# A change to a kernel

A Trainium2 kernel in raw Bass for eight cores. Each change is traced through the code before it is run; then its result is given, and at the end why.

## The inputs

From the reference program:

~~~python
D_MODEL = 1024
BATCH = 1
SEQ = 1024
DEPTH = 1
N_META = 16
BLOCK_Q = 128
HEAD_DIM = 64
N_HEADS_DIFF = 8
DIFF_V_DIM = 2 * HEAD_DIM
D_QK_DIFF = 2 * N_HEADS_DIFF * HEAD_DIM
D_DIFF = N_HEADS_DIFF * DIFF_V_DIM
N_HEADS_SB = 16
D_SB = N_HEADS_SB * HEAD_DIM
D_FF = 4 * D_MODEL
ROPE_THETA = 10000.0
EPS = 1e-6
IN_SIZES = [D_QK_DIFF, D_QK_DIFF, D_DIFF, D_SB, D_SB, D_SB, D_MODEL, D_MODEL]
D_IN = sum(IN_SIZES)
kernel_name = "hybrid_diffattn_stickbreaking_gated"
_drawn_inputs = setup_inputs
def setup_inputs(seed: int = 0) -> dict:
    key = jax.random.key(seed)
    ks = jax.random.split(key, 16)
    nrm = jax.random.normal
    f32 = jnp.float32
    return {
        "x": nrm(ks[0], (BATCH, SEQ, D_MODEL), f32),
        "meta_tokens": nrm(ks[1], (N_META, D_MODEL), f32),
        "norm_mix_g": 1.0 + 0.02 * nrm(ks[2], (DEPTH, D_MODEL), f32),
        "w_in": nrm(ks[3], (DEPTH, D_MODEL, D_IN), f32) * D_MODEL ** -0.5,
        "lambda_q1": 0.1 * nrm(ks[4], (DEPTH, HEAD_DIM), f32),
        "lambda_k1": 0.1 * nrm(ks[5], (DEPTH, HEAD_DIM), f32),
        "lambda_q2": 0.1 * nrm(ks[6], (DEPTH, HEAD_DIM), f32),
        "lambda_k2": 0.1 * nrm(ks[7], (DEPTH, HEAD_DIM), f32),
        "subln_g": 1.0 + 0.02 * nrm(ks[8], (DEPTH, DIFF_V_DIM), f32),
        "w_out_a": nrm(ks[9], (DEPTH, D_DIFF, D_MODEL), f32) * D_DIFF ** -0.5,
        "w_out_b": nrm(ks[10], (DEPTH, D_SB, D_MODEL), f32) * D_SB ** -0.5,
        "w_out": nrm(ks[11], (DEPTH, D_MODEL, D_MODEL), f32) * D_MODEL ** -0.5,
        "norm_mlp_g": 1.0 + 0.02 * nrm(ks[12], (DEPTH, D_MODEL), f32),
        "w_up": nrm(ks[13], (DEPTH, D_MODEL, D_FF), f32) * D_MODEL ** -0.5,
        "w_down": nrm(ks[14], (DEPTH, D_FF, D_MODEL), f32) * D_FF ** -0.5,
        "norm_final_g": 1.0 + 0.02 * nrm(ks[15], (D_MODEL,), f32),
    }
def setup_inputs(seed=0):
    import zlib
    import numpy as np
    out = dict(_drawn_inputs(seed))
    spreads = {}
    factors = {'norm_mix_g': 3.14,
     'lambda_k1': 4.285,
     'lambda_q2': 4.548,
     'subln_g': 18.262,
     'norm_mlp_g': 10.147,
     'norm_final_g': 22.929}
    for name, (base, spread) in spreads.items():
        noise = np.random.default_rng([zlib.crc32(name.encode()), seed]).standard_normal(out[name].shape)
        drawn = base * np.exp(spread * noise) if base else spread * noise
        out[name] = __import__('jax').numpy.asarray(drawn.astype(out[name].dtype))
    for name, factor in factors.items():
        out[name] = (out[name] * factor).astype(out[name].dtype)
    return out
~~~

## The kernel

This version passes the check below. Parts that the changes do not touch are left out, as marked.

~~~python
from contextlib import ExitStack
import itertools
import math
import numpy as np
import concourse.bass as bass
from concourse import mybir
F32 = mybir.dt.float32
F32R = mybir.dt.float32r
ALU = mybir.AluOpType
ACT = mybir.ActivationFunctionType
AXX = mybir.AxisListType.X
CORES = 8
P = 128
BANK = 512
# ... lines 15 to 20 stand in the diff
HD = 64
UNITS = 8
D_FF = 4 * D
EPS = 1e-6
LAM_INIT = 0.8 - 0.6 * math.exp(-0.3 * 0)
SCALE = 1.0 / math.sqrt(HD)
NEG = -1.0e30
ROPE_THETA = 10000.0
K_CHUNKS = [(0, 352), (352, 344), (696, 344)]
KEY_TILES = SEQ // P + 1
TILE_GROUP = 3
GROUPS = KEY_TILES // TILE_GROUP
SLOT = KT * P
UNIT_SLOTS = 6
S_Q, S_KA, S_KB, S_V = 0, 2, 3, 4
GATE_PRODUCTS = 2 * D // BANK
GATE_SLOTS = 4
FIRST_GATE = UNITS * UNIT_SLOTS
N_SLOTS = FIRST_GATE + GATE_PRODUCTS * GATE_SLOTS
RAW, RING = 3, 4
GATE_RAW = RAW + 2
# ... lines 42 to 46 left out
P_Q, P_KA, P_KB, P_V, PRODUCTS = 0, 1, 4, 7, 16
WIDE = 4 * BANK
RAW2, RING2 = 8, 4
HEADS = ("A0", "A1", "B0", "B1")
SCORE_BUF = {"A0": 0, "A1": 1, "B0": 2, "B1": 1}
REST_BUF = {"B0": 3, "B1": 4}
TURN_BUF = {"A": 0, "B0": 2, "B1": 1}
# ... lines 54 to 108 left out
        for kind, what, g in items:
            yield UNITS, (n, 1), kind, UNITS - 1, what, g
ITEMS = list(pe_items())
TURN_NO = {(w, x, g): n for n, (_, _, k, w, x, g) in enumerate([i for i in ITEMS if i[2] == "turn"])}
PROB_NO = {k: n for n, k in enumerate([k for k in TURN_NO if k[1] != "q"])}
# ... lines 114 to 119 left out
def words(ap):
    return ap.bitcast(F32)
class Scratch:
# ... lines 123 to 131 left out
    def sb(self, name, shape, dt=F32):
        return self.ctx.enter_context(self.nc.sbuf_tensor(name, shape, dt))
    def sem(self, name):
        self.used.append(self.nc.alloc_semaphore(name))
        return self.used[-1]
    def sems(self, name, n):
        return [self.sem(f"{name}{i}") for i in range(n)]
def stage_attend(nc, ps, a, hn_hi, hn_lo, outs, o_ssum, o_gain, cos, sin, ident, wide_raw, wide_loaded):
    with Scratch(nc) as s:
# ... lines 141 to 148 left out
        at = s.sb("at", [P, 2, 2, TILE_GROUP * P], F32R)
# ... lines 150 to 162 left out
        mean_eps, rooted = s.sem("mean_eps"), s.sem("rooted")
        scaled, n_turned = s.sem("scaled"), s.sem("n_turned")
        n_hi_done, n_lo_done = s.sem("n_hi_done"), s.sem("n_lo_done")
        ident_zeroed, ident_made, zeroed = s.sem("ident_zeroed"), s.sem("ident_made"), s.sem("zeroed")
        tables, q_tables, lam_loaded = s.sem("tables"), s.sem("q_tables"), s.sem("lam_loaded")
        lam_step, lam_exp = s.sem("lam_step"), s.sem("lam_exp")
        w_loaded = s.sems("w_loaded", GATE_RAW)
        w_hi_done, w_lo_done, w_used = s.sem("w_hi_done"), s.sem("w_lo_done"), s.sem("w_used")
        q_done, ka_done, kb_done, v_done = s.sem("q_done"), s.sem("ka_done"), s.sem("kb_done"), s.sem("v_done")
        q_copied, ka_copied = s.sem("q_copied"), s.sem("ka_copied")
        q_step, q_roped = s.sem("q_step"), s.sem("q_roped")
        swapped = s.sems("swapped", 2)
        sin_done, cos_done, ka_added = s.sem("sin_done"), s.sem("cos_done"), s.sem("ka_added")
# ... lines 176 to 181 stand in the diff
        turned, t_hi_done, t_lo_done = s.sem("turned"), s.sem("t_hi_done"), s.sem("t_lo_done")
        valued, o_parted, o_summed, o_squared = s.sem("valued"), s.sem("o_parted"), s.sem("o_summed"), s.sem("o_squared")
        b_folded, b_shifted, b_summed = s.sem("b_folded"), s.sem("b_shifted"), s.sem("b_summed")
        gate_done, gate_copied = s.sem("gate_done"), s.sem("gate_copied")
        S_BANKS, T_BANK, O_BANK = (4, 5, 6), 3, 7
        N_BANKS = ((6, 7), (4, 5))
        norm_tiles = ["meta"] + list(range(SEQ // P)) + ["q"]
        x_bufs = [mask[:, 0:D], att[:, 0, 0:D], att[:, 1, 0:D], att[:, 2, 0:D], att[:, 3, 0:D], outs[:, 0, :], outs[:, 1, :],
# ... lines 190 to 195 stand in the diff
            t = norm_tiles[n]
            c0, m = norm_place(t)
            return ((hq_hi, hq_lo) if t == "q" else (hn_hi, hn_lo))[low][:, half * 4:half * 4 + 4, c0:c0 + m]
        def product_no(u, p):
            return PRODUCT_NO[u, p]
        def slot_no(u, i):
            return UNIT_SLOTS * u + (i if u else FIRST_SLOTS[i])
        def raw(n):
            at, before = (n % RAW, 0) if n < FIRST_GATE else ((n - FIRST_GATE) % GATE_RAW, FIRST_GATE)
# ... lines 205 to 207 left out
        def slot_used(n):
# ... lines 209 to 214 left out
            return {S_Q: (w_used, 2 * u + 1 if u else 2), S_Q + 1: (q_done, u + 1), S_KA: (ka_done, 3 * u + 3), S_KB: (kb_done, 3 * u + 3),
                    S_V: (w_used, 2 * u + 2 if u else 1), S_V + 1: (v_done, KEY_TILES * (u + 1))}[i]
        def head_a(x):
# ... lines 218 to 223 stand in the diff
            return w_lo[:, slot % RING, k * n:(k + 1) * n]
        with nc.Block() as block:
            @block.sync
            def _(sp):
                def load_x(n):
                    t = norm_tiles[n]
                    src = a["x_rows"] if t == "q" else a["meta_tokens"] if t == "meta" else a["x"][t * P:(t + 1) * P, :]
                    sp.dma_start(x_bufs[n][0:norm_place(t)[1], :], src).then_inc(x_loaded[n], 16)
                def load_w(n):
                    if n >= N_SLOTS:
                        return
                    if n == FIRST_GATE + RAW:
                        sp.wait_ge(ka_lo_done, 3 * UNITS)
# ... lines 237 to 264 left out
                for u in range(UNITS):
                    first = UNIT_SLOTS * u
# ... lines 267 to 280 left out
            def _(pe):
                def turn_tokens(n):
                    m = norm_place(norm_tiles[n])[1]
                    pe.wait_ge(scaled, n + 1)
                    for half in range(2):
                        if n >= 2:
                            pe.wait_ge(n_lo_done, 2 * (n - 2) + half + 1)
                        for x in range(4):
                            kt = half * 4 + x
                            mm = pe.transpose(ps[:, N_BANKS[n % 2][half], x * P:x * P + m],
                                              x_bufs[n][0:m, kt * P:(kt + 1) * P], ident[0:m, 0:m])
                        mm.then_inc(n_turned, 1)
                def wait_bank(u, p):
                    no = product_no(u, p) - 3
# ... lines 295 to 307 left out
                def queries(u, half):
                    out = ps[:, product_no(u, P_Q) % 3, 0:2 * P]
                    slot = slot_no(u, S_Q) + half
                    pe.wait_ge(w_lo_done, slot + 1)
                    for k in range(4 * half, 4 * half + 4):
# ... lines 313 to 315 left out
                        mm = pe.matmul(out, x_hi, hi(slot, k % 4, 2 * P), start=False, stop=(k == KT - 1))
                    mm.then_inc(q_done if half else w_used, 1)
                def gate_slot(n):
# ... lines 319 to 321 left out
                    out, slot = ps[:, product_no(UNITS, g) % 3, :], FIRST_GATE + n
                    pe.wait_ge(w_lo_done, slot + 1)
                    for j in range(2):
# ... lines 325 to 328 left out
                        mm = pe.matmul(out, x_hi, hi(slot, j, BANK), start=False, stop=(k == KT - 1))
                    mm.then_inc(gate_done if i == GATE_SLOTS - 1 else w_used, 1)
                def keys(u, b, c, half):
                    k0, n = K_CHUNKS[c]
                    slot = slot_no(u, (S_KA, S_KB)[b])
                    out = ps[:, product_no(u, (P_KA, P_KB)[b] + c) % 3, 0:n]
                    if c == 0:
                        pe.wait_ge(w_lo_done, slot + 1)
                    for k in range(4 * half, 4 * half + 4):
                        x_hi, x_lo = hn_hi[:, k, k0:k0 + n], hn_lo[:, k, k0:k0 + n]
                        pe.matmul(out, lo(slot, k, P), x_hi, start=(k == 0), stop=False)
                        pe.matmul(out, hi(slot, k, P), x_lo, start=False, stop=False)
                        mm = pe.matmul(out, hi(slot, k, P), x_hi, start=False, stop=(k == KT - 1))
                    if half:
# ... lines 343 to 353 stand in the diff
                        mm = pe.matmul(out, x_hi, hi(slot, k % 4, 2 * P), start=False, stop=(k == KT - 1))
                    if half:
                        mm.then_inc(v_done, 1)
                    elif t == KEY_TILES - 1:
                        mm.then_inc(w_used, 1)
# ... lines 359 to 373 left out
                def scores(u, head):
                    b, h = HEADS.index(head) // 2, HEADS.index(head) % 2
                    no = len(HEADS) * u + HEADS.index(head)
# ... lines 377 to 389 left out
                def turn(u, what, g):
                    no = TURN_NO[u, what, g]
                    if no:
                        pe.wait_ge(t_lo_done, no)
                    if what == "q":
                        pe.wait_ge(q_roped, u + 1)
                        for n in range(len(HEADS)):
                            mm = pe.transpose(ps[:, T_BANK, n * P:(n + 1) * P], q_twice[:, n, :, :].rearrange("p x c -> p (x c)"), ident[:, :])
# ... lines 398 to 403 left out
                    for x in range(TILE_GROUP):
                        k0 = key_col(g * TILE_GROUP + x)
                        mm = pe.transpose(ps[:, T_BANK, x * P:(x + 1) * P], att[:, TURN_BUF[what], k0:k0 + P], ident[:, :])
                    mm.then_inc(turned, 1)
                def weigh(u, what, g):
# ... lines 409 to 417 left out
                    for x in range(TILE_GROUP):
                        t, q = g * TILE_GROUP + x, slice(x * P, (x + 1) * P)
                        if what == "A":
                            out, val = ps[:, O_BANK, 0:2 * P], v[:, t, 0:2, :, :].rearrange("p h x c -> p (h x c)")
                            pe.matmul(out, at[:, ring, 1, q], val, start=(t == 0), stop=False)
                            mm = pe.matmul(out, at[:, ring, 0, q], val, start=False, stop=(t == KEY_TILES - 1))
# ... lines 424 to 440 left out
                for u in range(UNITS + 1):
                    for p, half in itertools.product(range(PRODUCTS if u else P_V), range(2)):
# ... lines 443 to 446 left out
                        while item is not None and item[:2] == (u, (p, half)):
                            _, _, kind, unit, what, g = item
# ... lines 449 to 456 left out
            def _(act):
# ... lines 458 to 499 left out
                def keys_a_high(u, c):
# ... lines 501 to 504 left out
                    act.activation(k_stack[0][0][0:HD, k0:k0 + n], rope[0:HD, j % 2, 0:n], ACT.Copy)
                    act.activation(k_stack[0][1][HD:P, k0:k0 + n], rope[HD:P, j % 2, 0:n], ACT.Copy).then_inc(ka_hi_done, 1)
                def keys_b_high(u, c):
                    j, (k0, n) = 3 * u + c, K_CHUNKS[c]
                    act.wait_ge(kb_done, j + 1)
                    if u:
                        act.wait_ge(scored, 3 * len(HEADS) * u)
# ... lines 512 to 525 stand in the diff
                    if what == "q":
                        if u:
                            act.wait_ge(scored, 3 * len(HEADS) * u)
                        act.activation(qt_hi[:, :], ps[:, T_BANK, :], ACT.Copy).then_inc(t_hi_done, 1)
                        return
                    no = PROB_NO[u, what, g]
                    if no >= 2:
                        act.wait_ge(valued, no - 1)
                    act.activation(at[:, no % 2, 0, :], ps[:, T_BANK, 0:TILE_GROUP * P], ACT.Copy).then_inc(t_hi_done, 1)
# ... lines 535 to 546 left out
                def shift_b(u, h):
                    whole, low = fold_place(h)
                    act.wait_ge(b_folded, 2 * u + h + 1)
                    if u:
                        act.wait_ge(b_summed, 2 * (u - 1) + h + 1)
                    act.activation(low, whole[HD:P, :], ACT.Copy).then_inc(b_shifted, 1)
                def out_part(u):
                    act.wait_ge(b_folded, 2 * u + 2)
                    act.wait_ge(q_roped, min(u + 2, UNITS))
                    if u:
                        act.wait_ge(o_summed, u)
                    act.activation(o_part[:, 0, :].rearrange("p (h c) -> p h c", c=HD), head_a(1), ACT.Copy, scale=z_inv[:, 0:1]).then_inc(o_parted, 1)
# ... lines 559 to 574 left out
                for n in range(len(norm_tiles)):
                    tokens_high(n)
                    for slot in SPLITS_BEHIND.get(n, ()):
                        split(slot)
                    if n + 2 < len(norm_tiles):
                        square(n + 2)
                    if n >= 2:
                        values_high(0, n - 2)
                values_high(0, KEY_TILES - 1)
# ... lines 584 to 589 stand in the diff
                copy_keys(0, 1)
                keys_a_high(0, 0)
                split(slot_no(1, S_Q))
# ... lines 593 to 624 left out
                split(slot_no(2, S_Q))
                turned_high(0, "B0", 2)
# ... lines 627 to 632 stand in the diff
                split(slot_no(2, S_Q + 1))
                values_high(1, 2)
                out_part(0)
                shift_b(0, 1)
# ... lines 637 to 640 left out
                for u in range(2, UNITS):
                    w, first = u - 1, UNIT_SLOTS * u
# ... lines 643 to 656 left out
                    split(first + UNIT_SLOTS)
# ... lines 658 to 662 left out
                    shift_b(w, 0)
                    turned_high(w, "B1", 1)
# ... lines 665 to 674 stand in the diff
                    out_square(w)
                    values_phase(u)
                w, first = UNITS - 1, FIRST_GATE
                turned_high(w, "A", 2)
                split(first + 2)
                split(first + 3)
                for n in range(N_SLOTS - FIRST_GATE):
                    for kind, what, group in GATE_ITEMS.get(n, []):
                        if kind == "turn":
# ... lines 684 to 695 left out
            def _(dve):
                def scale(n):
# ... lines 698 to 717 left out
                def add_sin(u, c):
# ... lines 719 to 721 left out
                    dve.tensor_tensor(rope[:, j % 2, 0:n], rope[:, j % 2, 0:n], rope[:, 2 + j % 2, 0:n], ALU.add).then_inc(ka_added, 1)
                def stack_low(b, src, k0, n):
                    for h in range(2):
                        own, other = slice(h * HD, (h + 1) * HD), slice((1 - h) * HD, (2 - h) * HD)
                        stack = k_stack[b][h]
                        last = dve.tensor_tensor(stack[other, k0:k0 + n], src[own, :], stack[own, k0:k0 + n], ALU.subtract)
                    return last
                def keys_a_low(u, c):
                    j, (k0, n) = 3 * u + c, K_CHUNKS[c]
                    dve.wait_ge(ka_hi_done, j + 1)
                    stack_low(0, rope[:, j % 2, 0:n], k0, n).then_inc(ka_lo_done, 1)
                def keys_b_low(u, c):
# ... lines 734 to 743 stand in the diff
                    if what == "q":
                        dve.tensor_tensor(qt_lo[:, :], ps[:, T_BANK, :], qt_hi[:, :], ALU.subtract).then_inc(t_lo_done, 1)
                        return
                    ring = PROB_NO[u, what, g] % 2
                    dve.tensor_tensor(at[:, ring, 1, :], ps[:, T_BANK, 0:TILE_GROUP * P], at[:, ring, 0, :], ALU.subtract).then_inc(t_lo_done, 1)
                def add_mask(u, head):
                    no, strict = len(HEADS) * u + HEADS.index(head), int(head[0] == "B")
# ... lines 751 to 776 left out
                def scan(u, head):
                    no = 2 * u + (0 if head == "B0" else 1)
# ... lines 779 to 785 left out
                def fold_b(u, h):
                    whole, _ = fold_place(h)
                    dve.wait_ge(valued, VALUE_NO[u, f"B{h}", GROUPS - 1] + 1)
                    if u:
                        dve.wait_ge(b_shifted, 2 * (u - 1) + h + 1)
                        dve.wait_ge(b_summed, 2 * (u - 1) + h + 1)
                    dve.tensor_reduce(whole, ps[:, O_BANK, 2 * P:4 * P].rearrange("p (x c) -> p c x", x=2), AXX, ALU.add).then_inc(b_folded, 1)
# ... lines 793 to 810 left out
                    turned_low(u, "A", 1)
                    values_low(u, 8)
# ... lines 813 to 818 stand in the diff
                    if n:
                        tokens_low(n - 1)
                        for slot in SPLITS_BEHIND.get(n - 1, ()):
                            split(slot)
# ... lines 823 to 825 left out
                for t in (KEY_TILES - 2, KEY_TILES - 1):
# ... lines 827 to 888 left out
                split(slot_no(2, S_Q))
                turned_low(0, "B0", 2)
# ... lines 891 to 896 stand in the diff
                turned_low(0, "B1", 2)
                values_low(1, 1)
                row_max(1, 0)
                split(slot_no(2, S_Q + 1))
                fold_b(0, 1)
# ... lines 902 to 904 left out
                for u in range(2, UNITS):
                    w, first = u - 1, UNIT_SLOTS * u
# ... lines 907 to 916 left out
                    split(first + S_V + 1)
# ... lines 918 to 920 left out
                    add_sin(u, 1)
                    split(first + UNIT_SLOTS)
# ... lines 923 to 932 stand in the diff
                    keys_b_low(u, 2)
# ... lines 934 to 943 stand in the diff
                w, first = UNITS - 1, FIRST_GATE
                turned_low(w, "A", 2)
                split(first + 2)
                split(first + 3)
                for n in range(N_SLOTS - FIRST_GATE):
                    if n == 7:
                        fold_b(w, 0)
                    for kind, what, group in GATE_ITEMS.get(n, []):
                        if kind == "turn":
# ... lines 953 to 964 left out
            def _(pool):
                def rstd(n):
# ... lines 967 to 1017 left out
def stage_finish(nc, ps, a, outs, o_ssum, o_gain, gates, ident, wide_raw, w_loaded, out, stored):
    FC = D_FF // BANK
    def halves(x, g):
        return [("half", x, g, 0), ("half", x, g, 1)]
# ... lines 1022 to 1034 stand in the diff
    product_no = {t[:2]: n for n, t in enumerate([t for t in using if t[0] != "dn" and t[2] == 0])}
    N = len(using)
    ROWS_OF = {"ub": "ob", "ua": "oa", "wo": "m", "up": "hm"}
    T_BANKS, D_BANKS = (4, 5), (6, 7)
    with Scratch(nc) as s:
        w_hi, w_lo = s.sb("f_hi", [P, RING2, WIDE], F32R), s.sb("f_lo", [P, RING2, WIDE], F32R)
        x_rows, gain, last_gain = s.sb("f_x", [P, D]), s.sb("f_gain", [P, D]), s.sb("f_last_gain", [P, D])
        o_mean, o_root, o_rstd = s.sb("f_o_mean", [P, UNITS]), s.sb("f_o_root", [P, UNITS]), s.sb("f_o_rstd", [P, UNITS])
        merged = s.sb("f_merged", [P, D])
        y = merged
        ssum, rstd = s.sb("f_ssum", [P, 2]), s.sb("f_rstd", [P, 2])
        relu, r = s.sb("f_relu", [P, 2, BANK]), s.sb("f_r", [P, 2, BANK])
        gated = r[:, 0, :]
        wide = {x: [s.sb(f"f_{x}t{i}", [P, n * P], F32R) for i in range(2)] for x, n in (("oa", KT), ("ob", KT), ("r", KT))}
        wide["m"], wide["hm"] = wide["ob"], wide["oa"]
        w_hi_done, w_lo_done, w_used = s.sem("f_w_hi_done"), s.sem("f_w_lo_done"), s.sem("f_w_used")
        x_loaded, gains_loaded = s.sem("f_x_loaded"), s.sem("f_gains_loaded")
        o_meaned, o_rooted, o_inverted = s.sem("f_o_meaned"), s.sem("f_o_rooted"), s.sem("f_o_inverted")
        o_normed = s.sem("f_o_normed")
        ob_hi_done, ob_lo_done = s.sem("f_ob_hi_done"), s.sem("f_ob_lo_done")
        turned, hi_done, lo_done = s.sem("f_turned"), s.sem("f_hi_done"), s.sem("f_lo_done")
        done, emptied = s.sem("f_done"), s.sem("f_emptied")
        merged_done, added, relued = s.sem("f_merged_done"), s.sem("f_added"), s.sem("f_relued")
        squared, meaned, rooted, inverted, normed = (s.sem("f_squared"), s.sem("f_meaned"), s.sem("f_rooted"),
                                                     s.sem("f_inverted"), s.sem("f_normed"))
        source = {"oa": outs[:, 0, :], "m": merged[:, :], "hm": y[:, :]}
        slot_used, count = [], 0
        def splits_behind(at):
            if at + 1 < len(steps) and steps[at + 1][0] == "turn":
                return []
# ... lines 1065 to 1075 stand in the diff
            return w_lo[:, n % RING2, :]
        def split_done(n):
            return w_lo_done, n + 1
        def turned_rows(x, g, i):
            c = g % 2 * BANK
            return wide[x][i][:, c:c + BANK]
        with nc.Block() as block:
            @block.sync
            def _(sp):
                def load_w(n):
                    sp.wait_ge(*split_done(n - RAW2))
                    sp.dma_start(wide_raw(n), a["w_rows"][n]).then_inc(w_loaded[n % RAW2], 16)
                sp.dma_start(x_rows[:, :], a["x_rows"]).then_inc(x_loaded, 16)
                sp.dma_start(gain[:, :], a["norm_mlp_g"].broadcast_to([P, D])).then_inc(gains_loaded, 16)
                sp.dma_start(last_gain[:, :], a["norm_final_g"].broadcast_to([P, D])).then_inc(gains_loaded, 16)
                for n in range(RAW2, N):
# ... lines 1092 to 1098 stand in the diff
            def _(pe):
                def turn(x, g):
                    no = turn_no[x, g]
                    if no >= 2:
                        pe.wait_ge(lo_done, no - 1)
                    if x == "oa":
                        pe.wait_ge(o_normed, 1)
# ... lines 1106 to 1119 stand in the diff
                        bank, rows, tiles = ps[:, D_BANKS[i], :], "r", g
                        first, last = g == 0, g == FC - 1
                    else:
                        bank, rows, tiles = ps[:, product_no[x, g] % 4, :], ROWS_OF[x], i
                        first, last = i == 0, i == 1
                        if first and product_no[x, g] >= 4:
# ... lines 1126 to 1148 stand in the diff
                    if n >= N:
                        return
                    act.wait_ge(w_loaded[n % RAW2], 16 * (n // RAW2 + 1))
                    if n >= RING2:
                        act.wait_ge(*slot_used[n - RING2])
                    act.activation(high_part(n), wide_raw(n), ACT.Copy).then_inc(w_hi_done, 1)
                def high(x, g):
                    no, dst = turn_no[x, g], turned_rows(x, g, 0)
                    act.wait_ge(turned, no + 1)
                    if x == "m":
                        act.wait_ge(done, product_no["ub", 1] + 1)
                    if x == "hm":
                        act.wait_ge(done, product_no["ua", 1] + 1)
                    if x == "r" and g >= 2:
                        act.wait_ge(*slot_used[slot_of["dn", g - 2, 1]])
                    if x == "oa":
                        act.activation(dst, ps[:, T_BANKS[no % 2], :], ACT.Copy, scale=o_gain[:, 0:1]).then_inc(hi_done, 1)
                    else:
                        act.activation(dst, ps[:, T_BANKS[no % 2], :], ACT.Copy).then_inc(hi_done, 1)
                def row_norm(n):
                    act.wait_ge(added, 2 * n + 2)
                    junk = ps[:, 6 - 6 * n:8 - 6 * n, :].rearrange("p b c -> p (b c)")
# ... lines 1171 to 1176 stand in the diff
                    no = product_no["up", f]
# ... lines 1178 to 1184 stand in the diff
                    ob_high(g)
                    split(g)
                act.wait_ge(o_meaned, 1)
                act.activation(o_root[:, :], o_mean[:, :], ACT.Sqrt).then_inc(o_rooted, 1)
# ... lines 1189 to 1203 stand in the diff
                    if n >= N:
                        return
                    dve.wait_ge(w_hi_done, n + 1)
                    dve.tensor_tensor(low_part(n), wide_raw(n), high_part(n), ALU.subtract).then_inc(w_lo_done, 1)
                def low(x, g):
                    no, dst, hi = turn_no[x, g], turned_rows(x, g, 1), turned_rows(x, g, 0)
                    dve.wait_ge(hi_done, no + 1)
                    if x == "oa":
                        dve.scalar_tensor_tensor(out=dst, in0=ps[:, T_BANKS[no % 2], :], scalar=o_gain[:, 0:1], in1=hi,
                                                 op0=ALU.mult, op1=ALU.subtract).then_inc(lo_done, 1)
                    else:
                        dve.tensor_tensor(dst, ps[:, T_BANKS[no % 2], :], hi, ALU.subtract).then_inc(lo_done, 1)
                def empty(x, g):
                    no = product_no[x, g]
                    bank, c = ps[:, no % 4, :], slice(g * BANK, (g + 1) * BANK)
                    dve.wait_ge(done, no + 1)
                    if x == "ub":
                        dve.tensor_tensor(merged[:, c], bank, gates[1][:, c], ALU.mult).then_inc(emptied, 1)
                    elif x == "ua":
                        if g:
                            dve.wait_ge(merged_done, 1)
                        dve.tensor_tensor(gated[:, :], bank, gates[0][:, c], ALU.mult).then_inc(emptied, 1)
                        dve.wait_ge(emptied, no + 1)
                        dve.tensor_tensor(merged[:, c], merged[:, c], gated[:, :], ALU.add).then_inc(merged_done, 1)
                    elif x == "wo":
                        if g == 0:
                            dve.wait_ge(x_loaded, 16)
# ... lines 1231 to 1248 stand in the diff
                dve.tensor_scalar(o_mean[:, :], o_ssum[:, :], 1.0 / P, EPS, ALU.mult, ALU.add).then_inc(o_meaned, 1)
                def ob_low(g):
                    dve.wait_ge(ob_hi_done, g + 1)
                    dve.tensor_tensor(turned_rows("ob", g, 1), outs[:, 1, g * BANK:(g + 1) * BANK], turned_rows("ob", g, 0),
# ... lines 1253 to 1257 left out
                dve.reciprocal(o_rstd[:, :], o_root[:, :]).then_inc(o_inverted, 1)
                dve.wait_ge(o_inverted, 1)
                oa = outs[:, 0, :].rearrange("p (h c) -> p h c", c=P)
                dve.tensor_tensor(oa, oa, o_rstd[:, :].unsqueeze(2).broadcast_to([P, UNITS, P]), ALU.mult).then_inc(o_normed, 1)
# ... lines 1262 to 1283 stand in the diff
    with ExitStack() as keep:
        ps = keep.enter_context(nc.psum_tensor("banks", [P, 8, BANK], F32))
        ident = keep.enter_context(nc.sbuf_tensor("ident", [P, P], F32))
# ... lines 1287 to 1289 left out
        outs = keep.enter_context(nc.sbuf_tensor("outs", [P, 2, D], F32))
        cos, sin = (keep.enter_context(nc.sbuf_tensor(x, [P, L], F32)) for x in ("cos", "sin"))
        with ExitStack() as first:
            hn_hi, hn_lo = (first.enter_context(nc.sbuf_tensor(x, [P, KT, L], F32R)) for x in ("hn_hi", "hn_lo"))
# ... lines 1294 to 1304 left out
def unit_slots(w_in):
    w = w_in.reshape(KT, P, 8, UNITS, P)
    qa, ka, va, qb, kb, vb, ga, gb = range(8)
    slots = []
    for u in range(UNITS):
# ... lines 1310 to 1313 left out
        slots += [both[i].transpose(1, 0, 2).reshape(P, SLOT) for i in range(2)]
    for g in range(GATE_PRODUCTS):
        wide = w_in[:, ga * D + g * BANK:ga * D + (g + 1) * BANK].reshape(GATE_SLOTS, 2, P, BANK)
        slots += [wide[i].transpose(1, 0, 2).reshape(P, SLOT) for i in range(GATE_SLOTS)]
    return np.ascontiguousarray(np.stack(slots))
def row_slots(w_out_a, w_out_b, w_out, w_up, w_down):
    def wide(w, k0, c0):
        return w[k0 * P:(k0 + 4) * P, c0:c0 + BANK].reshape(4, P, BANK).transpose(1, 0, 2).reshape(P, WIDE)
    def product(w, c):
# ... lines 1323 to 1331 stand in the diff
    import concourse.bacc as _bacc
    from concourse.bass_utils import run_bass_kernel_spmd as _run
# ... lines 1334 to 1360 left out
~~~

## The check

Each version is built for the chip and then run in the instruction-level simulator with its race detector on. The run must end, and the outputs must be finite and agree with the reference within bounds. A version can fail by a data race, a semaphore race, a deadlock, NaN or inf, wrong values, a read of memory that it has not written, or a refusal by the build. The simulator fills memory that was never written with NaN and refuses most reads of bytes that still belong to an earlier tile.

## Change 1, to the kernel above

~~~diff
--- before.py
+++ after.py
@@ -15,6 +15,7 @@
 D = 1024
 KT = D // P
 META = 16
+LOW_AT = 32
 SEQ = 1024
 L = META + SEQ
 ROWS = SEQ // CORES
@@ -176,6 +177,7 @@
         ka_hi_done, ka_lo_done = s.sem("ka_hi_done"), s.sem("ka_lo_done")
         kb_hi_done, kb_lo_done = s.sem("kb_hi_done"), s.sem("kb_lo_done")
         v_hi_done, v_lo_done = s.sem("v_hi_done"), s.sem("v_lo_done")
+        meta_stacked, meta_shifted, meta_summed = s.sem("meta_stacked"), s.sem("meta_shifted"), s.sem("meta_summed")
         scored, masked, maxed, shifted = s.sem("scored"), s.sem("masked"), s.sem("maxed"), s.sem("shifted")
         exped, z_inverted, z_coefed, mixed = s.sem("exped"), s.sem("z_inverted"), s.sem("z_coefed"), s.sem("mixed")
         split_b, scanned, taken = s.sem("split_b"), s.sem("scanned"), s.sem("taken")
@@ -190,6 +192,8 @@
                   cos[:, 0:D], sin[:, 0:D], att[:, 4, 0:D]]
         gain = rope[:, :, :].rearrange("p a c -> p (a c)")[:, 0:D]
         junk = s.sb("junk", [P, D])
+        meta_stack = s.sb("meta_stack", [P, KT, LOW_AT + META], F32R)
+        meta_low, meta_sum = junk[0:META, 4 * P:6 * P], junk[0:META, 6 * P:8 * P]
         def norm_place(t):
             return (0, ROWS) if t == "q" else (0, META) if t == "meta" else (META + t * P, P)
         def normed(n, low, half):
@@ -218,6 +222,8 @@
             return ps[:, O_BANK, 0:2 * P].rearrange("p (h x c) -> p h x c", h=2, x=2)[:, :, x, :]
         def fold_place(h):
             return junk[:, (2 * h) * P:(2 * h + 1) * P], junk[0:HD, (2 * h + 1) * P:(2 * h + 2) * P]
+        def value_sums(u, t):
+            return meta_sum if u and t == 0 else ps[0:META if t == 0 else P, product_no(u, P_V + t) % 3, 0:2 * P]
         def hi(slot, k, n):
             return w_hi[:, slot % RING, k * n:(k + 1) * n]
         def lo(slot, k, n):
@@ -343,11 +349,18 @@
                         mm.then_inc((ka_done, kb_done)[b], 1)
                 def values(u, t, half):
                     k0, m = key_col(t), META if t == 0 else P
-                    out = ps[0:m, product_no(u, P_V + t) % 3, 0:2 * P]
+                    out = ps[0:LOW_AT + META if u and t == 0 else m, product_no(u, P_V + t) % 3, 0:2 * P]
                     slot = slot_no(u, S_V) + half
                     if t == 0:
                         pe.wait_ge(w_lo_done, slot + 1)
+                    if u == 1 and t == 0 and half == 0:
+                        pe.wait_ge(meta_stacked, 2)
                     for k in range(4 * half, 4 * half + 4):
+                        if u and t == 0:
+                            x = meta_stack[:, k, :]
+                            pe.matmul(out, x, lo(slot, k % 4, 2 * P), start=(k == 0), stop=False)
+                            mm = pe.matmul(out, x, hi(slot, k % 4, 2 * P), start=False, stop=(k == KT - 1))
+                            continue
                         x_hi, x_lo = hn_hi[:, k, k0:k0 + m], hn_lo[:, k, k0:k0 + m]
                         pe.matmul(out, x_hi, lo(slot, k % 4, 2 * P), start=(k == 0), stop=False)
                         pe.matmul(out, x_lo, hi(slot, k % 4, 2 * P), start=False, stop=False)
@@ -512,14 +525,21 @@
                     bank = ps[:, product_no(u, P_KB + c) % 3, 0:n]
                     act.activation(k_stack[1][0][0:HD, k0:k0 + n], bank[0:HD, :], ACT.Copy)
                     act.activation(k_stack[1][1][HD:P, k0:k0 + n], bank[HD:P, :], ACT.Copy).then_inc(kb_hi_done, 1)
+                def meta_shift(u):
+                    act.wait_ge(v_done, KEY_TILES * u + 1)
+                    if u > 1:
+                        act.wait_ge(meta_summed, u - 1)
+                    act.activation(meta_low, ps[LOW_AT:LOW_AT + META, product_no(u, P_V) % 3, 0:2 * P], ACT.Copy).then_inc(meta_shifted, 1)
                 def values_high(u, t):
                     m = META if t == 0 else P
+                    if u and t == 0:
+                        act.wait_ge(meta_summed, u)
                     act.wait_ge(v_done, KEY_TILES * u + t + 1)
                     if u:
                         act.wait_ge(valued, 3 * GROUPS * u - GROUPS + 1 + t // TILE_GROUP)
                     else:
                         act.wait_ge(zeroed, 3)
-                    act.activation(v[0:m, t, :, 0, :], ps[0:m, product_no(u, P_V + t) % 3, 0:2 * P].rearrange("p (b c) -> p b c", c=HD),
+                    act.activation(v[0:m, t, :, 0, :], value_sums(u, t).rearrange("p (b c) -> p b c", c=HD),
                                    ACT.Copy).then_inc(v_hi_done, 1)
                 def turned_high(u, what, g):
                     act.wait_ge(turned, TURN_NO[u, what, g] + 1)
@@ -584,6 +604,9 @@
                 split(slot_no(0, S_KA))
                 copy_queries(0)
                 split(slot_no(0, S_KB))
+                act.wait_ge(zeroed, 4)
+                act.activation(meta_stack[:, :, 0:META], hn_hi[:, :, 0:META], ACT.Copy).then_inc(meta_stacked, 1)
+                act.activation(meta_stack[:, :, LOW_AT:LOW_AT + META], hn_lo[:, :, 0:META], ACT.Copy).then_inc(meta_stacked, 1)
                 act.wait_ge(lam_step, 4)
                 act.activation(lam_s[:, 2:4], lam_s[:, 0:2], ACT.Exp).then_inc(lam_exp, 1)
                 copy_keys(0, 0)
@@ -627,6 +650,7 @@
                 turned_high(0, "B1", 0)
                 turned_high(0, "B1", 1)
                 shift_b(0, 0)
+                meta_shift(1)
                 values_high(1, 0)
                 values_high(1, 1)
                 turned_high(0, "B1", 2)
@@ -665,10 +689,11 @@
                     keys_b_high(u, 2)
                     turned_high(w, "B1", 2)
                     split(first + UNIT_SLOTS + 1)
+                    meta_shift(u)
+                    out_part(w)
+                    shift_b(w, 1)
                     values_high(u, 0)
                     values_high(u, 1)
-                    out_part(w)
-                    shift_b(w, 1)
                     exp(u, 0)
                     values_high(u, 2)
                     values_high(u, 3)
@@ -734,10 +759,16 @@
                     j, (k0, n) = 3 * u + c, K_CHUNKS[c]
                     dve.wait_ge(kb_hi_done, j + 1)
                     stack_low(1, ps[:, product_no(u, P_KB + c) % 3, 0:n], k0, n).then_inc(kb_lo_done, 1)
+                def meta_add(u):
+                    dve.wait_ge(meta_shifted, u)
+                    if u > 1:
+                        dve.wait_ge(v_hi_done, KEY_TILES * (u - 1) + 1)
+                        dve.wait_ge(v_lo_done, KEY_TILES * (u - 1) + 1)
+                    dve.tensor_tensor(meta_sum, ps[0:META, product_no(u, P_V) % 3, 0:2 * P], meta_low, ALU.add).then_inc(meta_summed, 1)
                 def values_low(u, t):
                     m = META if t == 0 else P
                     dve.wait_ge(v_hi_done, KEY_TILES * u + t + 1)
-                    dve.tensor_tensor(v[0:m, t, :, 1, :], ps[0:m, product_no(u, P_V + t) % 3, 0:2 * P].rearrange("p (b c) -> p b c", c=HD),
+                    dve.tensor_tensor(v[0:m, t, :, 1, :], value_sums(u, t).rearrange("p (b c) -> p b c", c=HD),
                                       v[0:m, t, :, 0, :], ALU.subtract).then_inc(v_lo_done, 1)
                 def turned_low(u, what, g):
                     dve.wait_ge(t_hi_done, TURN_NO[u, what, g] + 1)
@@ -813,6 +844,7 @@
                 dve.memset(ones[:, :], 1.0).then_inc(zeroed, 1)
                 dve.memset(words(v[:, 0, :, :, :].rearrange("p h x c -> p (h x c)")), 0.0).then_inc(zeroed, 1)
                 dve.memset(minus_half[:, :], -0.5).then_inc(zeroed, 1)
+                dve.memset(words(meta_stack[:, :, :].rearrange("p k c -> p (k c)")), 0.0).then_inc(zeroed, 1)
                 dve.wait_ge(g_loaded, 16)
                 for n in range(len(norm_tiles)):
                     scale(n)
@@ -891,6 +923,7 @@
                 turned_low(0, "B1", 0)
                 fold_b(0, 0)
                 turned_low(0, "B1", 1)
+                meta_add(1)
                 values_low(1, 0)
                 sum_b(0, 0)
                 add_mask(1, "A0")
@@ -923,10 +956,10 @@
                     times_cos(u, 2)
                     keys_a_low(u, 1)
                     turned_low(w, "B1", 0)
+                    fold_b(w, 0)
                     add_sin(u, 2)
                     keys_b_low(u, 0)
                     keys_a_low(u, 2)
-                    fold_b(w, 0)
                     keys_b_low(u, 1)
                     sum_b(w, 0)
                     turned_low(w, "B1", 1)
@@ -934,10 +967,11 @@
                     turned_low(w, "B1", 2)
                     split(first + UNIT_SLOTS + 1)
                     add_mask(u, "A0")
+                    meta_add(u)
                     row_max(u, 0)
+                    fold_b(w, 1)
                     values_low(u, 0)
                     values_low(u, 1)
-                    fold_b(w, 1)
                     out_sum(w)
                     sum_b(w, 1)
                     values_phase(u)
@@ -1022,13 +1056,15 @@
     def turn_of(x, g):
         return [("turn", x, g, 0)]
     steps = halves("ub", 0) + turn_of("oa", 0) + turn_of("oa", 1) + halves("ub", 1) + halves("ua", 0)
-    steps += [("half", "ua", 1, 0)] + turn_of("m", 0) + [("half", "ua", 1, 1), ("half", "wo", 0, 0), ("half", "wo", 1, 0)] + turn_of("m", 1)
-    steps += [("half", "wo", 0, 1), ("half", "wo", 1, 1)] + turn_of("hm", 0) + turn_of("hm", 1) + halves("up", 0)
-    steps += [("half", "up", 1, 0)] + turn_of("r", 0) + [("half", "up", 1, 1)]
+    steps += [("half", "ua", 1, 0)] + turn_of("m", 0) + [("half", "ua", 1, 1), ("half", "wo", 0, 0)] + turn_of("m", 1)
+    steps += [("half", "wo", 1, 0), ("half", "wo", 0, 1), ("front", "wo", 1, 1)] + turn_of("hm", 0) + [("half", "wo", 1, 1)]
+    steps += [("front", "up", 0, 0)] + turn_of("hm", 1) + [("half", "up", 0, 0), ("half", "up", 1, 0), ("half", "up", 0, 1), ("half", "up", 1, 1)]
+    steps += [("half", "up", 2, 0)] + turn_of("r", 0) + [("half", "up", 2, 1)]
     for f in range(1, FC):
-        steps += halves("up", f) if f > 1 else []
+        steps += halves("up", f + 1) if 1 < f < FC - 1 else []
         steps += [("half", "dn", f - 1, 0)] + turn_of("r", f) + [("half", "dn", f - 1, 1)]
     steps += halves("dn", FC - 1)
+    fronts = {t[1:] for t in steps if t[0] == "front"}
     turn_no = {t[1:3]: n for n, t in enumerate([t for t in steps if t[0] == "turn"])}
     using = [t[1:] for t in steps if t[0] == "half"]
     slot_of = {t: n for n, t in enumerate(using)}
@@ -1065,11 +1101,15 @@
             first = at
             while steps[first][0] == "turn":
                 first -= 1
+            if steps[first][0] == "front":
+                return []
             return [slot_of[steps[first][1:]] + RING2]
         for x, g, i in using:
             last = x != "dn" and i == 1
             count += not last
             slot_used.append((done, product_no[x, g] + 1) if last else (w_used, count))
+        wo = slot_of["wo", 0, 0] + RING2
+        LOW_SPLITS = {("wo", 1, 0): (), ("wo", 0, 1): (wo + 1,), ("wo", 1, 1): (wo + 2,), ("up", 0, 0): (wo + 3, wo + 4)}
         def high_part(n):
             return w_hi[:, n % RING2, :]
         def low_part(n):
@@ -1092,7 +1132,7 @@
                     load_w(n)
                 for half in range(2):
                     c = slice(half * BANK, (half + 1) * BANK)
-                    sp.wait_ge(normed, half + 2)
+                    sp.wait_ge(normed, half + 3)
                     sp.dma_start(out[:, c], y[:, c]).then_inc(stored, 16)
                 sp.wait_ge(stored, 32)
             @block.tensor
@@ -1106,14 +1146,14 @@
                     elif x == "m":
                         pe.wait_ge(merged_done, g + 1)
                     elif x == "hm":
-                        pe.wait_ge(normed, 1)
+                        pe.wait_ge(normed, g + 1)
                     elif x == "r":
                         pe.wait_ge(emptied, product_no["up", g] + 1)
                     src = r[:, g % 2, :] if x == "r" else source[x][:, g * BANK:(g + 1) * BANK]
                     for i in range(4):
                         mm = pe.transpose(ps[:, T_BANKS[no % 2], i * P:(i + 1) * P], src[:, i * P:(i + 1) * P], ident[:, :])
                     mm.then_inc(turned, 1)
-                def half(x, g, i):
+                def half(x, g, i, tiles4):
                     slot = slot_of[x, g, i]
                     ring = slot % RING2
                     if x == "dn":
@@ -1126,23 +1166,26 @@
                             pe.wait_ge(emptied, product_no[x, g] - 3)
                     if x == "ub" and g == 0:
                         pe.wait_ge(ob_lo_done, tiles + 1)
-                    elif g == 0 or x == "dn":
+                    elif g == 0 or x == "dn" or rows == "hm":
                         pe.wait_ge(lo_done, turn_no[rows, tiles] + 1)
                     if slot == slot_of["dn", 0, 0]:
                         pe.wait_ge(squared, 1)
                     pe.wait_ge(*split_done(slot))
                     x_hi, x_lo = turned_rows(rows, tiles, 0), turned_rows(rows, tiles, 1)
-                    for k in range(4):
+                    for k in tiles4:
                         kc, wc = slice(k * P, (k + 1) * P), slice(k * BANK, (k + 1) * BANK)
                         pe.matmul(bank, x_hi[:, kc], w_lo[:, ring, wc], start=(first and k == 0), stop=False)
                         pe.matmul(bank, x_lo[:, kc], w_hi[:, ring, wc], start=False, stop=False)
                         mm = pe.matmul(bank, x_hi[:, kc], w_hi[:, ring, wc], start=False, stop=(last and k == 3))
-                    mm.then_inc(slot_used[slot][0], 1)
+                    if tiles4[-1] == 3:
+                        mm.then_inc(slot_used[slot][0], 1)
                 for kind, x, g, i in steps:
                     if kind == "turn":
                         turn(x, g)
+                    elif kind == "front":
+                        half(x, g, i, (0, 1))
                     else:
-                        half(x, g, i)
+                        half(x, g, i, (2, 3) if (x, g, i) in fronts else (0, 1, 2, 3))
             @block.scalar
             def _(act):
                 def split(n):
@@ -1171,6 +1214,7 @@
                     if n:
                         act.wait_ge(emptied, len(product_no))
                     act.activation(junk, x_rows[:, :], ACT.Square, accum_out=ssum[:, n:n + 1]).then_inc(squared, 1)
+                def row_root(n):
                     act.wait_ge(meaned, n + 1)
                     act.activation(rstd[:, n:n + 1], ssum[:, n:n + 1], ACT.Sqrt).then_inc(rooted, 1)
                 def rectify(f):
@@ -1178,7 +1222,9 @@
                     act.wait_ge(done, no + 1)
                     if f >= 2:
                         act.wait_ge(emptied, no - 1)
-                    act.activation(relu[:, f % 2, :], ps[:, no % 4, :], ACT.Relu).then_inc(relued, 1)
+                    if f == 0:
+                        act.wait_ge(inverted, 1)
+                    act.activation(relu[:, f % 2, :], ps[:, no % 4, :], ACT.Relu, scale=rstd[:, 0:1]).then_inc(relued, 1)
                 def ob_high(g):
                     act.activation(turned_rows("ob", g, 0), outs[:, 1, g * BANK:(g + 1) * BANK], ACT.Copy).then_inc(ob_hi_done, 1)
                 for g in range(2):
@@ -1189,15 +1235,18 @@
                 for n in range(2, RING2):
                     split(n)
                 for at, (kind, x, g, i) in enumerate(steps):
+                    if kind == "front":
+                        continue
                     if kind == "turn":
-                        if x == "hm" and g == 0:
+                        high(x, g)
+                        if x == "hm" and g == 1:
                             row_norm(0)
-                        high(x, g)
                     elif x == "up" and i == 1:
                         rectify(g)
                     for n in splits_behind(at):
                         split(n)
                 row_norm(1)
+                row_root(1)
             @block.vector
             def _(dve):
                 def split(n):
@@ -1231,18 +1280,20 @@
                         dve.tensor_tensor(x_rows[:, c], bank, x_rows[:, c], ALU.add).then_inc(emptied, 1)
                         dve.wait_ge(emptied, no + 1)
                         dve.sem_inc(added, 1)
+                        if g == 0:
+                            dve.wait_ge(gains_loaded, 32)
+                        dve.tensor_tensor(y[:, c], x_rows[:, c], gain[:, c], ALU.mult).then_inc(normed, 1)
                     else:
                         dve.wait_ge(relued, g + 1)
                         if g >= 2:
                             dve.wait_ge(turned, turn_no["r", g - 2] + 1)
                         dve.scalar_tensor_tensor(out=r[:, g % 2, :], in0=bank, scalar=0.0, in1=relu[:, g % 2, :],
                                                  op0=ALU.max, op1=ALU.mult).then_inc(emptied, 1)
-                def row_rstd(n):
+                def row_mean(n):
                     dve.wait_ge(squared, n + 1)
                     dve.tensor_scalar(ssum[:, n:n + 1], ssum[:, n:n + 1], 1.0 / D, EPS, ALU.mult, ALU.add).then_inc(meaned, 1)
-                    dve.wait_ge(rooted, n + 1)
-                    dve.reciprocal(rstd[:, n:n + 1], rstd[:, n:n + 1]).then_inc(inverted, 1)
-                    dve.wait_ge(inverted, n + 1)
+                def row_inverse(n, of):
+                    dve.reciprocal(rstd[:, n:n + 1], of[:, n:n + 1]).then_inc(inverted, 1)
                 def row_scale(n, row_gain, c):
                     dve.scalar_tensor_tensor(out=y[:, c], in0=x_rows[:, c], scalar=rstd[:, n:n + 1], in1=row_gain[:, c],
                                              op0=ALU.mult, op1=ALU.mult).then_inc(normed, 1)
@@ -1262,22 +1313,27 @@
                 for n in range(2, RING2):
                     split(n)
                 for at, (kind, x, g, i) in enumerate(steps):
+                    if kind == "front":
+                        continue
                     if kind == "turn":
-                        if x == "hm" and g == 0:
-                            dve.wait_ge(gains_loaded, 32)
-                            row_rstd(0)
-                            row_scale(0, gain, slice(0, D))
                         low(x, g)
+                        if x == "hm" and g == 1:
+                            row_mean(0)
+                            dve.wait_ge(meaned, 1)
+                            row_inverse(0, ssum)
                     elif x != "dn" and i == 1:
                         empty(x, g)
-                    for n in splits_behind(at):
+                    for n in LOW_SPLITS[steps[at][1:]] if kind == "half" and steps[at][1:] in LOW_SPLITS else splits_behind(at):
                         split(n)
                 for half in range(2):
                     c = slice(half * BANK, (half + 1) * BANK)
                     dve.wait_ge(*slot_used[N - 2 + half])
-                    dve.wait_ge(normed, 1)
+                    dve.wait_ge(normed, 2)
                     dve.tensor_tensor(x_rows[:, c], ps[:, D_BANKS[half], :], x_rows[:, c], ALU.add).then_inc(added, 1)
-                row_rstd(1)
+                row_mean(1)
+                dve.wait_ge(rooted, 1)
+                row_inverse(1, rstd)
+                dve.wait_ge(inverted, 2)
                 for half in range(2):
                     row_scale(1, last_gain, slice(half * BANK, (half + 1) * BANK))
 def build(nc, a, out):
@@ -1323,9 +1379,9 @@
         return [wide(w, k0, c * BANK) for k0 in (0, 4)]
     slots = [x for w in (w_out_b, w_out_a) for c in range(2) for x in product(w, c)]
     slots += [wide(w_out, k0, c * BANK) for k0 in (0, 4) for c in range(2)]
-    slots += product(w_up, 0)
+    slots += [wide(w_up, k0, c * BANK) for k0 in (0, 4) for c in range(2)] + product(w_up, 2)
     for f in range(D_FF // BANK):
-        slots += product(w_up, f + 1) if f + 1 < D_FF // BANK else []
+        slots += product(w_up, f + 2) if 0 < f < D_FF // BANK - 2 else []
         slots += [wide(w_down, 4 * f, c * BANK) for c in range(2)]
     return np.ascontiguousarray(np.stack(slots))
 def kernel(**inputs):
~~~

### Trace

1. Hunks in order.
 - `LOW_AT = 32`; three semaphores `meta_stacked`, `meta_shifted`, `meta_summed`.
 - SBUF `meta_stack` [128, 8, 48] F32R; views `meta_low` = junk columns 512:768 and `meta_sum` = 768:1024, partitions 0:16.
 - PE `values`: for u >= 1, t = 0, stacked stationary operand, output partitions 0:48.
 - ACT: `meta_shift`, new wait in `values_high`, fill of `meta_stack`, `out_part`/`shift_b` moved ahead of `values_high(u, 0)`.
 - DVE: `meta_add`, a fourth `zeroed` memset, `fold_b(w, 0)` and `fold_b(w, 1)` moved earlier.
 - Finish stage: new `steps` with "front" entries, `LOW_SPLITS`, `normed` counts, `row_norm`/`row_root`, scaled `rectify`, `y` made at `wo`, `w_rows` reordered.

2. Meta product arithmetic. Columns 0:16 of `meta_stack` hold the high part, 32:48 the low part, 16:32 zero. The two matmuls per k give rows 0:16 = hi·lo + hi·hi and rows 32:48 = lo·lo + lo·hi. Their sum is the old three terms plus lo·lo, which is closer to exact. `start=(k == 0)` occurs once, in half 0, and clears quadrants 0 and 1 of the bank, all that is written. `continue` leaves `mm` set, so `v_done` still fires as before.

3. Who fills `meta_stack`? DVE zeroes it with the fourth `zeroed` increment; ACT waits `zeroed >= 4` and copies both parts; PE waits `meta_stacked >= 2` at u = 1. Does ACT's read of `hn_lo` have an order after DVE's `tokens_low(0)`? The memset precedes `tokens_low`, so `zeroed` does not give it. But ACT has already run `values_high(0, 0)`, which waits `v_done >= 1`, incremented by PE matmuls that read `hn_lo` themselves. The order arrives through PE, given PE's own wait on that operand, which lies in omitted lines.

4. `zeroed` count: printed increments are ones, v and minus_half, matching `act.wait_ge(zeroed, 3)`; the new memset makes 4 on the same engine. It resolves.

5. Operand legality. `meta_shift` reads PSUM partitions 32:48 and writes SBUF 0:16 on ScalarE, one input starting on a quadrant. `meta_add` has one PSUM input and one SBUF input; the Trainium skill's PSUM page permits at most one tensor from PSUM on VectorE. `values_low` at t = 0 reads two SBUF inputs, both starting at partition 0, the same quadrant.

6. Handshake at u = 1: ACT `meta_shift(1)` waits `v_done >= 10`, raises `meta_shifted` to 1. DVE `meta_add(1)` waits 1, raises `meta_summed` to 1. ACT `values_high(1, 0)` waits 1; DVE `values_low` waits `v_hi_done >= 10`. At u = 2: `meta_shift` waits `meta_summed >= 1`, so `meta_low` is free; `meta_add` waits `v_hi_done >= 10` and `v_lo_done >= 10`, so `meta_sum` is free. At u = 7 the numbers are `v_done` 64, `meta_summed` 6, `v_hi_done` 55. No cycle among these.

7. Can a bank be overwritten early? DVE `meta_add` follows ACT's read through `meta_shifted`, and both `v_hi_done` and `v_lo_done` for t = 0 come after `meta_summed`. Whichever the omitted `wait_bank` uses covers the two new reads. ACT and DVE do not read that bank together, so no collision.

8. Junk overlap. `fold_place` gives columns 0:256 and 256:512; the new views begin at 512. The squares in the norm prologue run on ACT before `meta_shift(1)`. Whether `out_square` touches columns from 512 is in omitted lines.

9. Moved folds: does `fold_b(w, 1)` ahead of `values_low(u, 0)` close a loop? It waits `valued` for the last B1 group. If PE issued that `weigh` after `values(u, 3)`, PE would wait for `v_lo_done` of t = 0, which is now behind the fold. By `wait_bank` alone, the old order allowed it as late as `values(u, 4)`. The printed order puts `turned_low(w, "B1", 2)` before `values_low(u, 0)`, so the turn is already ahead of `values(u, 3)`; the place of the weigh is in the omitted `pe_items`. On ACT, `out_part` and `shift_b(w, 1)` depend on the same fold, which no longer needs values 0. Nothing printed completes a cycle, but this remains the open risk.

10. `fold_b(w, 0)` moves ahead of `keys_b_low(u, 0)`. A loop closes if the last B0 weigh comes after `values(u, 0)` on PE. The fold directly after `turned_low(w, "B1", 0)` matches unit 0's printed order, and its `b_shifted` and `b_summed` waits concern the unit before. No printed line closes a loop.

11. Finish numbering. Slots: wo00 8, wo10 9, wo01 10, wo11 11, up00 12, up10 13, up01 14, up11 15, up20 16, up21 17, dn00 18. `row_slots` emits `w_out` and the first two `w_up` products with k0 outer, then product 2, dn 0, then up 3 and dn 1, through up 7 at f = 5; it agrees with `steps`. Products: wo 4, 5, up0 6, up1 7, up7 13; `done` rises in that order.

12. Splits. ACT: after m1 12, wo10 13, wo01 14, half wo11 15, up00 16, up10 17, up01 18, up11 19, r0 20. The turns hm0 and hm1 return [] because a front precedes them. DVE: m1 12, wo10 none, wo01 13, wo11 14, up00 15 and 16, up10 17. Neither engine skips or repeats a slot.

13. Deadlock trial. PE front wo11 needs `w_lo_done >= 12`, given in the ua11 step. Turn hm0 needs `normed >= 1` from `empty("wo", 0)`, which waits `done >= 5`, already incremented by wo01. PE half wo11 raises `done` to 6. Front up00 needs `lo_done >= 5`, `w_lo_done >= 13`, `emptied >= 3`. Turn hm1 needs `normed >= 2` from `empty("wo", 1)`. up01 needs `lo_done >= 6` and low split 14, up11 low split 15, whose high half ACT makes after `done >= 6`. DVE's split 16 waits ACT's, which waits up00's `w_used`. It all advances; fronts do not increment and the second call does.

14. `y = merged`: does the write in `empty("wo", 0)` overtake the m transposes? Both m turns precede wo01 on PE, and `done >= 5` follows them; the skill's TensorE page states that MATMULs complete in order.

15. Scaling. `row_inverse(0, ssum)` gives rstd = 1/(mean + eps), the squared inverse root. `relu` is scaled by it and then multiplied by max(bank, 0), giving the square of the normalized ReLU. Correct. `rectify(0)` waits `inverted >= 1`; DVE waits `squared`, then `meaned >= 1`.

16. Tail. `row_root(1)` waits `meaned >= 2` and is the only `rooted` increment, matching the wait for 1. `inverted` reaches 2. Stores wait `normed` 3 and 4. `row_norm(1)` waits `emptied >= 14` and four `added`. Banks 0 and 1 are free then.

17. Weighing: arithmetic, counts and new buffers close. The riskiest new access is PE's 48-partition product read by two engines, closed by `meta_shifted` and `meta_summed`; the residual doubt is the weigh placement of step 9. The forecast is a pass.

Verdict before the run: it passes the check (chance of passing: 77 in 100).

### Result

The version passed the check.

## Why change 1 passed

A near version failed with a data race:

~~~text
RaceCondition: Single-core race (core 0)
WRITE(junk) without proper synchronization with prior op WRITE(junk) which is Activation instruction #106, but this WRITE is only synchronized with Activation instructions through #104.
Prior Instruction I-5133 : ACT Activation wait:S[b_folded]>=1 out=[dt.float32@junk_set+128:[[1024, 64], [1, 128]]] in=[dt.float32@junk_set+65536:[[1024, 64], [1, 128]], 0, 1, 0] func=ActivationFunctionType.Copy  update:S[b_shifted]++1
Current Instruction I-5135 : ACT Activation wait:S[v_done]>=10 out=[dt.float32@junk_set:[[1024, 16], [1, 256]]] in=[dt.float32@banks_set+132096:[[4096, 16], [1, 256]], 0, 1, 0] func=ActivationFunctionType.Copy  update:S[meta_shifted]++1
~~~

From that version to this one:

~~~diff
--- before.py
+++ after.py
@@ -194,5 +194,5 @@
         junk = s.sb("junk", [P, D])
         meta_stack = s.sb("meta_stack", [P, KT, LOW_AT + META], F32R)
-        meta_low, meta_sum = junk[0:META, 0:2 * P], junk[0:META, 2 * P:4 * P]
+        meta_low, meta_sum = junk[0:META, 4 * P:6 * P], junk[0:META, 6 * P:8 * P]
         def norm_place(t):
             return (0, ROWS) if t == "q" else (0, META) if t == "meta" else (META + t * P, P)
@@ -970,7 +970,7 @@
                     meta_add(u)
                     row_max(u, 0)
+                    fold_b(w, 1)
                     values_low(u, 0)
                     values_low(u, 1)
-                    fold_b(w, 1)
                     out_sum(w)
                     sum_b(w, 1)
~~~

The near version broke at the scratch for the split meta row, which lies in `junk`, a buffer that is already shared. `fold_place` gives head 0 columns 0:256 and head 1 columns 256:512. What keeps the new views clear of both is `meta_low, meta_sum = junk[0:META, 4 * P:6 * P], junk[0:META, 6 * P:8 * P]`, columns 512:768 and 768:1024.

The near version had `junk[0:META, 0:2 * P]` for `meta_low`. Its message names ACT I-5133, which reads `junk` from partition 64 and writes partitions 0:64, columns 128:256, raising `b_shifted`: this is `shift_b(0, 0)`. Against it stands I-5135, writing partitions 0:16, columns 0:256, after waiting only `v_done` >= 10: this is `meta_shift(1)`. They share 16 partitions by 128 columns. `v_done` is raised by PE and says nothing about the earlier ACT write, which signals through `b_shifted`.

The message shows that queue position did not count: two writes of the same bytes on ACT need an order by a wait or an explicit drain. At columns 512 and up the two writes are disjoint, so no wait is needed between them.

The second hunk of that diff mends a separate fault, which the message does not report. With `fold_b(w, 1)` behind `values_low(u, 0)`, DVE waits for the `v_hi_done` of `values_high(u, 0)`. ACT issues that only after `out_part(w)`, which waits for `b_folded` >= 2 * w + 2, the count that this same fold raises. By the printed code the two engines would wait on each other from u = 2; the near run reported only the race. The simulator pass does not settle chip behaviour.

The trace in hindsight. The forecast was right. Step 8 decided the race, comparing columns 0:256 and 256:512 with views that "begin at 512". Step 9 covers the second hunk, where it says that `out_part` and `shift_b(w, 1)` depend on a fold that "no longer needs values 0". The recounts hold: 64, 6 and 55 at u = 7, low splits 12 to 17, `normed` 3 and 4.

Step 8 settles the squares by saying they "run on ACT before `meta_shift(1)`". The near run shows that such order alone is not accepted, so a semaphore chain must order them; its lines are partly left out.

Steps 3, 7, 8, 9 and 10 rested on left-out lines: PE's operand wait, `wait_bank`, `out_square` and the place of the weighs. For this simulator run the pass settles all of these doubts.

To carry over. When a change places new scratch inside a shared buffer, compare its partitions and columns with every other writer's, and require an order by a wait or an explicit drain for any overlap even when both writes sit on the ACT queue.
